# A change to a kernel

A Trainium2 kernel in raw Bass. Each change is traced through the code before it is run; then its result is given, and at the end why.

## The inputs

From the reference program:

~~~python
D_MODEL = 1024
BATCH = 1
SEQ = 256
DEPTH = 1
DEC_BATCH = 1
DEC_SEQ = 1024
PAST_LEN = 128
A_HEADS = 8
A_HEAD_DIM = 64
A_WIDTH = A_HEADS * A_HEAD_DIM
A_CONV = 5
A_CHUNK = 64
B_GROUPS = ((128, 1), (512, 4), (2048, 16))
B_HEADS_PER_GROUP = 4
B_HEADS = B_HEADS_PER_GROUP * len(B_GROUPS)
B_HEAD_DIM = 64
B_WIDTH = B_HEADS * B_HEAD_DIM
B_OUT_WIDTH = B_HEADS_PER_GROUP * B_HEAD_DIM
B_BLOCK = 64
N_EXPERTS = 16
D_EXPERT = 1024
CAPACITY_FACTOR = 2
EPS = 1e-6
NEG = -1e30
SPLIT_POINTS = (3 * A_WIDTH,
                4 * A_WIDTH,
                4 * A_WIDTH + 2 * A_HEADS,
                4 * A_WIDTH + 4 * A_HEADS,
                4 * A_WIDTH + 4 * A_HEADS + 3 * B_WIDTH)
IN_WIDTH = 4 * A_WIDTH + 4 * A_HEADS + 3 * B_WIDTH + 2 * D_MODEL
kernel_name = "hybrid_deltanet_dilated_attn_ec_moe_encoder"
_drawn_inputs = setup_inputs
def setup_inputs(seed: int = 0) -> dict:
    key = jax.random.key(seed)
    ks = jax.random.split(key, 20)
    f32 = jnp.float32
    nrm = lambda k, shape, scale: jax.random.normal(k, shape, f32) * scale
    dt0 = jnp.exp(jax.random.uniform(ks[6], (DEPTH, 2, A_HEADS), f32, math.log(1e-3), math.log(1e-1)))
    return {
        "x_prompt": nrm(ks[0], (BATCH, SEQ, D_MODEL), 1.0),
        "x_sample": nrm(ks[1], (DEC_BATCH, DEC_SEQ, D_MODEL), 1.0),
        "norm_mix": 1.0 + nrm(ks[2], (DEPTH, D_MODEL), 0.02),
        "w_in": nrm(ks[3], (DEPTH, D_MODEL, IN_WIDTH), D_MODEL ** -0.5),
        "conv_w": nrm(ks[4], (DEPTH, A_CONV, 3 * A_WIDTH), A_CONV ** -0.5),
        "a_log": jnp.log(jax.random.uniform(ks[5], (DEPTH, 2, A_HEADS), f32, 1.0, 16.0)),
        "dt_bias": dt0 + jnp.log(-jnp.expm1(-dt0)),
        "a_norm": 1.0 + nrm(ks[7], (DEPTH, A_HEAD_DIM), 0.02),
        "w_proj_a": nrm(ks[8], (DEPTH, A_WIDTH, D_MODEL), A_WIDTH ** -0.5),
        "w_proj_b": nrm(ks[9], (DEPTH, B_OUT_WIDTH, D_MODEL), B_OUT_WIDTH ** -0.5),
        "w_out": nrm(ks[10], (DEPTH, D_MODEL, D_MODEL), D_MODEL ** -0.5),
        "norm_ffn": 1.0 + nrm(ks[11], (DEPTH, D_MODEL), 0.02),
        "w_router": nrm(ks[12], (DEPTH, D_MODEL, N_EXPERTS), D_MODEL ** -0.5),
        "w_gate": nrm(ks[13], (DEPTH, N_EXPERTS, D_MODEL, D_EXPERT), D_MODEL ** -0.5),
        "w_up": nrm(ks[14], (DEPTH, N_EXPERTS, D_MODEL, D_EXPERT), D_MODEL ** -0.5),
        "w_down": nrm(ks[15], (DEPTH, N_EXPERTS, D_EXPERT, D_MODEL), D_EXPERT ** -0.5),
        "norm_final": 1.0 + nrm(ks[16], (D_MODEL,), 0.02),
    }
def setup_inputs(seed=0):
    import zlib
    import numpy as np
    out = dict(_drawn_inputs(seed))
    spreads = {}
    factors = {'norm_mix': 2.969, 'a_norm': 4.656, 'norm_ffn': 3.375, 'norm_final': 2.861}
    for name, (base, spread) in spreads.items():
        noise = np.random.default_rng([zlib.crc32(name.encode()), seed]).standard_normal(out[name].shape)
        drawn = base * np.exp(spread * noise) if base else spread * noise
        out[name] = __import__('jax').numpy.asarray(drawn.astype(out[name].dtype))
    for name, factor in factors.items():
        out[name] = (out[name] * factor).astype(out[name].dtype)
    return out
~~~

## The kernel

This version passes the check below. Parts that the changes do not touch are left out, as marked.

~~~python
from contextlib import ExitStack, contextmanager
from dataclasses import dataclass
import numpy as np
import concourse.bass as bass
from concourse import mybir
ALU = mybir.AluOpType
ACT = mybir.ActivationFunctionType
F32 = mybir.dt.float32
U32 = mybir.dt.uint32
AX = mybir.AxisListType
P = 128
D = 1024
KT = D // P
TS, TP = 1024, 256
T = TS + TP
NT = T // P
# ... lines 17 to 20 left out
A_TILES = 12
TOK_COLS = 3360
TOK_BLOCK = 336
TOK_BLOCKS = TOK_COLS // TOK_BLOCK
@contextmanager
def signals(nc):
    held = []
    def signal(name):
        held.append(nc.alloc_semaphore(name))
# ... lines 30 to 33 left out
HEADS, HD = 8, 64
CH = 64
STEPS = T // CH
# ... lines 37 to 55 left out
        sb = lambda n, s, d=F32: ctx.enter_context(nc.sbuf_tensor(n, s, d))
        ps = lambda n, s: ctx.enter_context(nc.psum_tensor(n, s, F32))
        sem = ctx.enter_context(signals(nc))
# ... lines 59 to 140 left out
GROUPS = (1, 4, 16)
def phase_channels(nc, io, dr, nT, nT_lo, ident):
    with ExitStack() as ctx:
        sb = lambda n, s, d=F32: ctx.enter_context(nc.sbuf_tensor(n, s, d))
        ps = lambda n, s: ctx.enter_context(nc.psum_tensor(n, s, F32))
        sem = ctx.enter_context(signals(nc))
# ... lines 147 to 150 left out
        power = sb("ch_power", [P, A_TILES])
        headsum = sb("ch_headsum", [P, P])
# ... lines 153 to 186 left out
        with nc.Block() as block:
            @block.sync
            def _(sp):
# ... lines 190 to 198 left out
                def store(c, b):
                    sp.wait_ge(kn_done, c + 1)
                    for h in range(2):
                        part = slice(HD * h, HD * h + HD)
                        for lo, hi, at in ((0, S_STEPS, 0), (S_STEPS, STEPS, GAP - T)):
                            dst = dr["qkv_ch"][lo:hi, :, bass.ds(2 * c + h, 1), :].rearrange("n d h t -> d (n h) t")
                            sp.dma_start(dst, kn[part, b, lo * CH + at:hi * CH + at].rearrange("p (n t) -> p n t", t=CH)).then_inc(kn_out[b], 16)
# ... lines 206 to 215 left out
            def _(pool):
# ... lines 217 to 220 left out
                def store(c, b, i):
                    pool.wait_ge(tok_done, 3 * c + 3)
                    pool.dma_start(dr["qkv_tok"][:, bass.ds(c * P, P)].rearrange("(t p) c -> p t c", p=P), tok[:, b]).then_inc(tok_out[b], 16)
# ... lines 224 to 282 left out
            def _(act):
# ... lines 284 to 325 left out
                def permute(c, b, dilation, j):
# ... lines 327 to 330 left out
                    length = (TS if j < 2 else TP) // dilation
# ... lines 332 to 351 left out
            def _(dve):
# ... lines 353 to 366 left out
                def convolve(c, b):
# ... lines 368 to 370 left out
                    for j in range(CONV):
# ... lines 372 to 374 left out
                        else:
                            dve.wait_ge(conv_step, CONV * c + j)
                            dve.scalar_tensor_tensor(out=conv[:], in0=raw[:, b, j:j + GAP], scalar=tap, in1=conv[:],
                                                     op0=ALU.mult, op1=ALU.add).then_inc(conv_step, 1)
# ... lines 379 to 390 left out
GH = 4
WIN = 2 * P
OUT_W = GH * HD + 2 * GH
V_ROWS = QK_COLS
UNIT_HEADS = [2 * (s % 2) + s // 2 for s in range(GH)]
LOADED_AHEAD = 3
UNITS = 3 * NT
ORDER = (*range(TS // P, NT), *range(TS // P))
V_RING = 5
V_BLOCKS = NT + 2
def v_blocks(n):
    low = n if ORDER[n] >= TS // P else n + 1
    return low, low + 1
def bias_of(t, g):
# ... lines 405 to 411 stand in the diff
        sem = ctx.enter_context(signals(nc))
# ... lines 413 to 419 stand in the diff
        negmax = sb("at_negmax", [P, 2, GH])
        stage = sb("at_stage", [P, LOADED_AHEAD, 3, OUT_W])
# ... lines 422 to 431 stand in the diff
        max_done = sem("at_max_done")
        neg_done = sem("at_neg_done")
        exp_done = sem("at_exp_done")
# ... lines 435 to 439 left out
        def places_of(t):
            tile = ORDER[t]
            prompt = tile >= TS // P
# ... lines 443 to 445 left out
            for g, f in enumerate(GROUPS):
                length = n // f
                rows = dr["att_out"][first:first + n, g * OUT_W:(g + 1) * OUT_W].rearrange("(t f) c -> f t c", f=f)
                if length >= P:
                    phase, at = (tile * P) // length, (tile * P) % length
                    out.append((rows[phase, at:at + P, :], (slice(0, P), g)))
                else:
                    for x in range(P // length):
                        out.append((rows[tile * (P // length) + x], (slice(x * length, (x + 1) * length), g)))
# ... lines 455 to 480 stand in the diff
                def store(t):
                    for rows, part in places_of(t):
                        sp.wait_ge(row_done, 3 * t + part[1] + 1)
                        sp.dma_start(rows, stage[part[0], t % LOADED_AHEAD, part[1], :]).then_inc(stored[t % LOADED_AHEAD], 16)
                for t in range(NT):
# ... lines 486 to 501 stand in the diff
                def score(u):
                    t, g = u // 3, u % 3
                    b = t % LOADED_AHEAD
                    pe.wait_ge(qk_loaded[b][g], 32 * (t // LOADED_AHEAD + 1))
                    if u >= 2:
                        pe.wait_ge(biased, u - 1)
                    for h in range(GH):
                        rows = slice(HD * (h % 2), HD * (h % 2) + HD)
# ... lines 510 to 520 left out
                def weigh(u):
# ... lines 522 to 525 left out
                    blocks = v_blocks(t)
# ... lines 527 to 544 left out
            def _(act):
                def rows_out(u):
                    t, g = u // 3, u % 3
                    act.wait_ge(weighed, u + 1)
                    act.copy(stage[:, t % LOADED_AHEAD, g, 0:GH * HD], values[:, u % 2, 0:GH * HD]).then_inc(row_done, 1)
# ... lines 550 to 554 left out
                def exponentials(u):
                    t, g = u // 3, u % 3
                    b = t % LOADED_AHEAD
# ... lines 558 to 560 left out
                    act.activation(negmax[:, u % 2, :], stage[:, b, g, GH * HD:GH * HD + GH], ACT.Copy, scale=-1.0).then_inc(neg_done, 1)
                    act.wait_ge(neg_done, u + 1)
                    if u >= 3:
                        act.wait_ge(turned_done, u - 2)
                    for slot, h in enumerate(UNIT_HEADS):
# ... lines 566 to 571 stand in the diff
                    if 0 <= u - 2 < UNITS:
                        turned_out(u - 2)
                    if u < UNITS:
                        exponentials(u)
            @block.vector
            def _(dve):
                def maxima(u):
# ... lines 579 to 590 stand in the diff
                    top = stage[:, b, g, GH * HD:GH * HD + GH]
                    dve.tensor_reduce(top.rearrange("p (j r) -> p r j", r=2), s[:, u % 2].rearrange("p (r j) c -> p r j c", r=2), AX.X, ALU.max).then_inc(max_done, 1)
                def turned_out(u):
                    dve.wait_ge(turned_done, u + 1)
# ... lines 595 to 597 left out
                for u in range(UNITS + 2):
                    if u < UNITS:
                        maxima(u)
# ... lines 601 to 623 stand in the diff
    return s, (S_STEPS + STEPS if prompt else S_STEPS) - 1 - s
def bc_head(a, n=HD):
    return a.unsqueeze(2).to_broadcast([P, NH, n])
BETA_AT, ALPHA_AT, V_AT, Z_AT, GATE_AT = 0, 16, 32, 800, 1312
COLS = 5 * HEADS
GROUP_COUNT = TOK_BLOCKS * NT
def step_at(s):
    return 21 + 15 * s // 4
def phase_tokens(nc, io, dr, nT, nT_lo, ident):
    with ExitStack() as ctx:
        sb = lambda n, s, d=F32: ctx.enter_context(nc.sbuf_tensor(n, s, d))
        ps = lambda n, s: ctx.enter_context(nc.psum_tensor(n, s, F32))
        sem = ctx.enter_context(signals(nc))
# ... lines 637 to 641 left out
        stage = sb("tk_stage", [P, 2, NT, TOK_BLOCK])
        bias = sb("dc_bias", [P, 2, HEADS])
        rate = sb("dc_rate", [P, 2, HEADS])
        tri = sb("dc_tri", [P, 3, P])
# ... lines 646 to 653 left out
        rows = sb("sc_rows", [P, 2, 2 * NH, CH])
        cols = sb("sc_cols", [P, 2, 5, NH])
# ... lines 656 to 658 left out
        causal = sb("sc_causal", [P, CH])
        own = sb("sc_own", [P, CH // BLK])
# ... lines 661 to 668 left out
        stored = [sem(f"tk_stored{b}") for b in range(2)]
        mm_done = sem("tk_mm_done")
        copied = {0: sem("tk_copied_act"), 1: sem("tk_copied_dve")}
# ... lines 672 to 680 left out
        qk_loaded = [sem(f"sc_qk_loaded{b}") for b in range(2)]
# ... lines 682 to 688 left out
        decay_done = sem("sc_decay_done")
        bdecay_done = sem("sc_bdecay_done")
        qt_done = sem("sc_qt_done")
# ... lines 692 to 697 stand in the diff
        halves = (slice(0, HD), slice(HD, P))
        def chunks_of(s):
            return places(s, s >= S_STEPS)
# ... lines 701 to 703 left out
        with nc.Block() as block:
            @block.sync
            def _(sp):
                def load_weights(c):
                    if c >= 1:
# ... lines 709 to 714 stand in the diff
                def store_decay():
                    sp.wait_ge(a_step, 9)
                    sp.dma_start(dr["cols"].rearrange("(t p) c -> p t c", p=P), dcols[:].rearrange("p t d k h -> p t (d k h)")).then_inc(dc_out, 16)
# ... lines 718 to 720 left out
                def load_step(s):
                    b = s % 2
                    if s == 0:
                        sp.wait_ge(dc_out, 48)
                    if s >= 2:
                        sp.wait_ge(prod_done, s - 1)
                        sp.wait_ge(qt_done, s - 1)
                        sp.wait_ge(growth_done, s - 1)
                        sp.wait_ge(bdecay_done, s - 1)
                    for d, chunk in enumerate(chunks_of(s)):
                        half = halves[d]
                        sp.dma_start(rows[half, b], dr["rows"][d, chunk:chunk + 1].rearrange("n r t -> (n r) t").partition_broadcast(HD)).then_inc(rows_loaded[b], 16)
                        sp.dma_start(cols[half, b].rearrange("p k h -> p (k h)"), dr["cols"][chunk * CH:chunk * CH + CH, COLS * d:COLS * d + COLS]).then_inc(rows_loaded[b], 16)
                        sp.dma_start(qk[half, b], dr["qkv_ch"][chunk, :, 0:2 * NH, :]).then_inc(qk_loaded[b], 16)
# ... lines 735 to 744 left out
                sp.dma_start(bias[:].rearrange("p d h -> p (d h)"), io["dt_bias"].partition_broadcast(P)).then_inc(dc_loaded, 16)
                sp.dma_start(rate[:].rearrange("p d h -> p (d h)"), io["a_log"].partition_broadcast(P)).then_inc(dc_loaded, 16)
                sp.dma_start(tri[:], io["tri"]).then_inc(dc_loaded, 16)
                sp.dma_start(causal[:], io["causal"]).then_inc(const_in, 16)
                sp.dma_start(own[:], io["own_block"]).then_inc(const_in, 16)
                for n in SLOTS_N:
# ... lines 751 to 757 stand in the diff
                    for s in due(n, -2):
# ... lines 759 to 766 stand in the diff
            def _(pool):
                pool.memset(zero, 0.0).then_inc(zeroed, 1)
                pool.wait_ge(zeroed, 1)
                for r in (0, PAD + TS, 2 * PAD + TS + TP):
                    pool.dma_start(dr["v_att"][:, r:r + PAD, :].rearrange("g p c -> p g c"), zero).then_inc(pads_built, 16)
                pool.wait_ge(stored[0], 32)
                pool.wait_ge(stored[1], 16)
                for g_, f in enumerate(GROUPS):
                    for base, at, length in ((PAD, 0, TS), (2 * PAD + TS, TS, TP)):
# ... lines 776 to 781 left out
            def _(pe):
                def multiply(n):
# ... lines 784 to 787 left out
                    if n >= BANKS:
                        pe.wait_ge(copied[t % 2], n // 2 - 1)
# ... lines 790 to 877 left out
            def _(dve):
# ... lines 879 to 954 left out
                def diagonal(s, done):
                    b = s % 2
                    blocks = laq[:, b, 0].rearrange("p h (k c) -> p h k c", c=BLK)
# ... lines 958 to 987 left out
INV_P = 80
AT_ONCE = 3
def transfers(count, r):
    return len(range(r, count, AT_ONCE))
PROBLEMS = NH
def inversion(nc, io, dr, sem, spare):
    pairs = [spare[0:INV_P, n:n + 2].rearrange("p s k c -> p s (k c)") for n in range(0, HELD, 2)]
# ... lines 995 to 1001 stand in the diff
    out = [sem(f"iv_out{r}") for r in range(AT_ONCE)]
# ... lines 1003 to 1021 stand in the diff
                m = BLK - 1 - n if d == 0 else n
                rows, known = (slice(0, m), slice(m, BLK)) if d == 0 else (slice(m + 1, BLK), slice(0, m + 1))
                shape = [INV_P, PROBLEMS, BLK - 1 - n, n + 1]
                t = term[:, d, 0:shape[1] * shape[2] * shape[3]].rearrange("p (q r c) -> p q r c", q=shape[1], r=shape[2])
                if n:
                    engine.wait_ge(rows_done, 2 * (n - 1) + d + 1)
                engine.tensor_tensor(t, over(u, d, slice(None), rows)[:, :, :, m].unsqueeze(3).to_broadcast(shape), over(x, d, known, slice(m, m + 1))[:, :, 0].unsqueeze(2).to_broadcast(shape),
                                     ALU.mult).then_inc(terms_done, 1)
                updates.append((over(x, d, known, rows), t))
            for d, (dst, t) in enumerate(updates):
                engine.wait_ge(terms_done, 2 * n + d + 1)
                engine.tensor_tensor(dst, dst, t, ALU.add).then_inc(rows_done, 1)
        engine.wait_ge(rows_done, 2 * (BLK - 1))
        for d in range(2):
            engine.tensor_copy(xt[:, d], x[:, d].rearrange("p r q c -> p c q r")).then_inc(turned, 1)
        engine.wait_ge(turned, 2)
        for form, src in ((0, xt), (1, x)):
            for n, (d, k, rows) in enumerate(parts):
                n += form * len(parts)
                if n >= AT_ONCE:
                    engine.wait_ge(out[n % AT_ONCE], 16 * (n // AT_ONCE))
# ... lines 1043 to 1049 stand in the diff
        body(c, c % RING, c // RING, False)
    with engine.Fori(1, S_STEPS // RING) as i:
        for b in range(RING):
            body(RING * i + b, b, i, False)
    for c in range(S_STEPS, STEPS):
        body(c, c % RING, c // RING, True)
LOADED_EARLY = 2
# ... lines 1057 to 1065 stand in the diff
        tok = chunk * CH
        engine.dma_start(kv[half].rearrange("p k h c -> p (k h c)"), dr["qkv_tok"][bass.ds(tok, CH), NH * HD:]).then_inc(loaded, 16)
        engine.dma_start(cols[half].rearrange("p k h -> p (k h)"), dr["cols"][bass.ds(tok, CH), COLS * d:COLS * d + COLS]).then_inc(loaded, 16)
@dataclass
class EarlyLoads:
    la: list
    blk: list
    kv: list
    cols: list
    masks: tuple
    const_in: object
    loaded: list
    def start(self, engine, io, dr):
# ... lines 1079 to 1085 stand in the diff
    masks = sb("dl_mask16", [P, CH]), sb("dl_mask32", [P, CH]), sb("dl_spread", [P, CH]), sb("dl_eye64", [P, HD])
    return EarlyLoads(**of, masks=masks, const_in=nc.alloc_semaphore("dl_const_in"), loaded=[nc.alloc_semaphore(f"dl_loaded{b}") for b in range(LOADED_EARLY)])
def phase_delta(nc, io, dr, begun, load_ahead):
    with ExitStack() as ctx:
        sb = lambda n, s, d=F32: ctx.enter_context(nc.sbuf_tensor(n, s, d))
        ps = lambda n, s: ctx.enter_context(nc.psum_tensor(n, s, F32))
        sem = ctx.enter_context(signals(nc))
        la = [*begun.la, *(sb(f"dl_la{r}", DELTA_SHAPES["la"]) for r in range(LOADED_EARLY, RING))]
        blk = [*begun.blk, *(sb(f"dl_blk{r}", DELTA_SHAPES["blk"]) for r in range(LOADED_EARLY, RING))]
        kv = [*begun.kv, *(sb(f"dl_kv{r}", DELTA_SHAPES["kv"]) for r in range(LOADED_EARLY, RING))]
        cols = [*begun.cols, *(sb(f"dl_cols{r}", DELTA_SHAPES["cols"]) for r in range(LOADED_EARLY, RING))]
# ... lines 1097 to 1108 left out
        mask16, mask32, spread, eye64 = begun.masks
# ... lines 1110 to 1115 left out
        loaded = [*begun.loaded, *(sem(f"dl_loaded{b}") for b in range(LOADED_EARLY, RING))]
        stored = [sem(f"dl_stored{b}") for b in range(2)]
# ... lines 1118 to 1126 left out
        with nc.Block() as block:
            @block.sync
            def _(sp):
                def load(s, b, i, prompt):
                    if early(s, LOADED_EARLY):
# ... lines 1132 to 1138 stand in the diff
                        sp.dma_start(dr["o_delta"][d, bass.ds(chunk * CH, CH), :], ostage[HD * d:HD * d + HD, b % 2].rearrange("p h c -> p (h c)")).then_inc(stored[b % 2], 16)
                def turn(s, b, i, prompt):
                    load(s, b, i, prompt)
                    if isinstance(s, int) and s == S_STEPS:
                        load_ahead(sp)
                    if not early(s, 3):
                        store(s - 3, b + 1, prompt and s - 3 >= S_STEPS)
# ... lines 1146 to 1148 left out
                for b in range(2):
                    sp.wait_ge(stored[b], 32 * STEPS // 2)
            @block.gpsimd
            def _(pool):
                pool.wait_ge(const_in, 64)
                def prepare(s, b, i, prompt):
                    pool.wait_ge(loaded[b], 16 * LOADS * (i + 1))
                    if not early(s, RING):
                        pool.wait_ge(os_done, s - RING + 1)
                    for form, dst, ready in ((0, x, x_ready), (1, xt, xt_ready)):
                        pool.tensor_tensor(dst[:, b].rearrange("p h (k c) -> p h k c", c=BLK), blk[b][:, form].unsqueeze(2).to_broadcast([P, NH, CH // BLK, BLK]),
                                           spread[:].rearrange("p (k c) -> p k c", c=BLK).unsqueeze(1).to_broadcast([P, NH, CH // BLK, BLK]), ALU.mult).then_inc(ready, 1)
                    pool.tensor_tensor(bg[:, b], cols[b][:, 0, :], cols[b][:, 1, :], ALU.mult).then_inc(bg_done, 1)
                    pool.tensor_tensor(rhs[:, b, :, 0, :], kv[b][:, 1], bc_head(cols[b][:, 0, :]), ALU.mult)
                    pool.wait_ge(bg_done, s + 1)
                    pool.tensor_tensor(rhs[:, b, :, 1, :], kv[b][:, 0], bc_head(bg[:, b]), ALU.mult).then_inc(rhs_ready, 1)
                    pool.tensor_tensor(la[b][:, KD], kv[b][:, 0], bc_head(cols[b][:, 2, :]), ALU.mult)
                    pool.tensor_tensor(ei[:, b], eye64[:].unsqueeze(1).to_broadcast([P, NH, HD]), bc_head(cols[b][:, 3, :]), ALU.mult).then_inc(prepared, 1)
# ... lines 1167 to 1286 left out
            def _(dve):
# ... lines 1288 to 1304 left out
                def carried(s, b):
# ... lines 1306 to 1309 left out
                    dve.tensor_tensor(paired(qeb[:]), paired(la[b][:, QT]), mq[:, :, :, 0, :], ALU.subtract).then_inc(mq_out, 1)
# ... lines 1311 to 1323 left out
def delta_constants():
    i = np.arange(P)
    d, r, c = (i[:, None] // CH), i[:, None] % CH, np.arange(CH)[None]
    causal = np.where(np.where(d == 0, c >= r, c <= r), 0.0, -1e30)
    own = r // BLK == np.arange(CH // BLK)[None]
    def below(n):
        pair = r // (2 * n) == c // (2 * n)
        fwd = pair & (d == 0) & (r % (2 * n) >= n) & (c % (2 * n) < n)
# ... lines 1332 to 1339 stand in the diff
HALF = 512
MIXER_WEIGHTS = 4
def shared_weights(nc, ctx, io):
    held = ctx.enter_context(nc.sbuf_tensor("weights", [P, HELD, KT, PIECE], F32))
    wide = [held[:, n:n + 2].rearrange("p s k c -> p (s k c)").rearrange("p (k c) -> p k c", c=D) for n in range(0, HELD, 2)]
    mixer = wide[0], wide[1][:, 0:2], wide[2:]
    mixer_ready = nc.alloc_semaphore("mixer_weights_ready")
    w_loaded = [nc.alloc_semaphore(f"expert_weights_{n}_loaded") for n in range(HELD)]
    def load_mixer(engine):
        rows = lambda w: w.rearrange("(k p) c -> p k c", p=P)
        for dst, src in ((mixer[0], rows(io["w_proj_a"])), (mixer[1], rows(io["w_proj_b"])),
                         (mixer[2][0], rows(io["w_out"])[:, 0:4]), (mixer[2][1], rows(io["w_out"])[:, 4:])):
            engine.dma_start(dst, src).then_inc(mixer_ready, 16)
    def load_expert(engine):
        for n in range(HELD):
            engine.dma_start(held[:, n], io["w_expert"][0, n]).then_inc(w_loaded[n], 16)
# ... lines 1356 to 1360 left out
def phase_merge(nc, io, dr, ident, weights, weights_ready, load_ahead):
    with ExitStack() as ctx:
        sb = lambda n, s, d=F32: ctx.enter_context(nc.sbuf_tensor(n, s, d))
        ps = lambda n, s: ctx.enter_context(nc.psum_tensor(n, s, F32))
        sem = ctx.enter_context(signals(nc))
# ... lines 1366 to 1403 left out
        S = {n: sem(f"mg_{n}") for n in (
            "osum", "sq", "sumsq", "ln_on", "rstd_on", "on1", "on2", "silu", "on_done", "m1", "m2", "dm", "eatt", "ed", "den", "rden", "wgt", "wv", "ob_done",
            "sig", "on_turned", "on_t", "y_done", "ga", "gb", "mixed", "mix_turned", "mix_t", "out_done", "x2", "sqx", "ln_x", "rstd_x", "hn", "hn_turned", "hn_t",
            "logits", "lmax", "lneg", "lexp", "lrec", "aff", "sample_turned", "prompt_turned", "afft", "merge", "const", "eps")}
# ... lines 1408 to 1415 left out
        with nc.Block() as block:
# ... lines 1417 to 1613 left out
            def _(dve):
# ... lines 1615 to 1619 left out
                def gated(t, h):
                    b, cols, n = t % 2, slice(h * 512, h * 512 + 512), 2 * t + h + 1
# ... lines 1622 to 1661 left out
                def residual(t, h):
                    b, cols = t % 2, slice(h * 512, h * 512 + 512)
# ... lines 1664 to 1697 left out
                    afft_step(dve.tensor_copy(afft[HALVES["prompt"], 0:TP], y[HALVES["prompt"], 1, 0:TP]))
                def eight_best(r):
                    rows = slice(0, 32 + EXPERTS) if r < ROUNDS - PROMPT_ROUNDS else slice(0, 64 + EXPERTS)
                    cols = slice(8 * r, 8 * r + 8)
# ... lines 1702 to 1737 left out
                dve.tensor_scalar(idx[HALVES["prompt"], CAP_S - CAP_P:], idx[HALVES["prompt"], CAP_S - CAP_P:], TS, None, ALU.add)
# ... lines 1739 to 1753 left out
PIECE = 2 * P
PIECES = [(kind, j) for j in range(4) for kind in ("gate", "up")] + [("down", j) for j in range(4)]
NP = len(PIECES)
HELD = 8
# ... lines 1758 to 1761 left out
        sb = lambda n, s, d=F32: ctx.enter_context(nc.sbuf_tensor(n, s, d))
        ps = lambda n, s: ctx.enter_context(nc.psum_tensor(n, s, F32))
        sem = ctx.enter_context(signals(nc))
# ... lines 1765 to 2124 left out
def phase_final(nc, io, dr, y):
    with ExitStack() as ctx:
        sb = lambda n, s, d=F32: ctx.enter_context(nc.sbuf_tensor(n, s, d))
        sem = ctx.enter_context(signals(nc))
# ... lines 2129 to 2132 left out
        loaded = [sem("fn_loaded_a"), sem("fn_loaded_b")]
        gain_in = sem("fn_gain_in")
        sumsq, mean_done, inv_done, rstd_done, y_done, out = (sem(f"fn_{n}") for n in ("sumsq", "mean", "inv", "rstd", "y", "out"))
        H = NT // 2
        tiles = lambda a, h: a[h * H * P:(h + 1) * H * P].rearrange("(t p) c -> p t c", p=P)
        with nc.Block() as block:
# ... lines 2139 to 2159 left out
            def _(dve):
                dve.wait_ge(gain_in, 16)
                for h in range(2):
                    cols = slice(h * H, h * H + H)
                    dve.wait_ge(sumsq, H * (h + 1))
                    dve.tensor_scalar(ss[:, 1, cols], ss[:, 0, cols], 1.0 / D, EPS, ALU.mult, ALU.add).then_inc(mean_done, 1)
                    dve.wait_ge(mean_done, h + 1)
                    dve.reciprocal(ss[:, 1, cols], ss[:, 1, cols]).then_inc(inv_done, 1)
                    dve.wait_ge(rstd_done, h + 1)
                    for t in range(h * H, h * H + H):
                        dve.scalar_tensor_tensor(out=xall[:, t, :], in0=xall[:, t, :], scalar=ss[:, 2, t:t + 1], in1=gain[:], op0=ALU.mult, op1=ALU.mult).then_inc(y_done, 1)
def layer(nc, io, y):
    dram = lambda n, s, d=F32: nc.dram_tensor(n, s, d, kind="Internal").ap()
    dr = dict(
        qkv_ch=dram("qkv_ch", [STEPS, HD, A_TILES * P // HD, CH]), qkv_tok=dram("qkv_tok", [T, A_TILES * P]),
        qk_att=dram("qk_att", [A_TILES * P, QK_COLS]), proj_tok=dram("proj_tok", [T, TOK_COLS]),
        cols=dram("cols", [T, 2 * COLS]), rows=dram("rows", [2, STEPS, 2 * HEADS, CH]),
# ... lines 2177 to 2181 left out
    with nc.sbuf_tensor("identity", [P, P], F32) as ident:
        with nc.sbuf_tensor("normed", [P, KT, T], F32R) as normed, nc.sbuf_tensor("normed_rest", [P, KT, T], F32R) as normed_lo:
            phase_norm(nc, io, normed, normed_lo, ident)
            phase_channels(nc, io, dr, normed, normed_lo, ident)
            phase_tokens(nc, io, dr, normed, normed_lo, ident)
        with ExitStack() as ctx:
# ... lines 2188 to 2194 stand in the diff
        phase_final(nc, io, dr, y)
def constants():
    i = np.arange(P)
    same = i[:, None] // CH == i[None] // CH
    tri = np.stack([same & (i[:, None] <= i[None]), same & (i[:, None] >= i[None]), same], 1)
# ... lines 2200 to 2206 stand in the diff
    w_in = a["w_in"][0]
    qkv_a = A_TILES * P
    qk_b = 2 * 3 * GH * HD
    z_at, z_end = qkv_a, qkv_a + TOK_COLS - (3 * GH * HD + 2 * D)
    v_at, gate_at = z_end + qk_b, z_end + qk_b + 3 * GH * HD
    return dict(
        x=np.concatenate([a["x_sample"][0], a["x_prompt"][0]]),
        norm_mix=a["norm_mix"], norm_ffn=a["norm_ffn"], norm_final=a["norm_final"].reshape(1, D), a_norm=a["a_norm"],
        w_ch=tiled(np.concatenate([w_in[:, :qkv_a], w_in[:, z_end:z_end + qk_b]], 1), P),
# ... lines 2216 to 2221 left out
def kernel(**inputs):
# ... lines 2223 to 2226 left out
    io = {n[3:]: nc.dram_tensor(n, a.shape, mybir.dt.from_np(a.dtype), kind="ExternalInput").ap() for n, a in arrays.items()}
# ... lines 2228 to 2231 left out
~~~

## The check

Each version is built for the chip and then run in the instruction-level simulator with its race detector on. The run must end, and the outputs must be finite and agree with the reference within bounds. A version can fail by a data race, a semaphore race, a deadlock, NaN or inf, wrong values, a read of memory that it has not written, or a refusal by the build. The simulator fills memory that was never written with NaN and refuses most reads of bytes that still belong to an earlier tile.

## Change 1, to the kernel above

~~~diff
--- before.py
+++ after.py
@@ -405,7 +405,7 @@
     if t >= TS // P:
         return (0 if t == TS // P else 2, 6, 7)[g]
     return ((0 if t == 0 else 2 if t == TS // P - 1 else 1), 3 + t % 2, 5)[g]
-def phase_attention(nc, io, dr, ident, spare, delta_loads):
+def phase_attention(nc, io, dr, ident, spare, begun):
     with ExitStack() as ctx:
         sb = lambda n, s, d=F32: ctx.enter_context(nc.sbuf_tensor(n, s, d))
         ps = lambda n, s: ctx.enter_context(nc.psum_tensor(n, s, F32))
@@ -413,7 +413,8 @@
         q = sb("at_q", [P, LOADED_AHEAD, 3, 2, P])
         k = sb("at_k", [P, LOADED_AHEAD, 3, 2, WIN])
         v = sb("at_v", [P, V_RING, 3, GH * HD])
-        bias = sb("at_bias", [P, BIASES, GH * WIN])
+        distance = spare[:, HELD - 1].rearrange("p k c -> p (k c)").rearrange("p (n c) -> p n c", n=BIASES)
+        bias = sb("at_bias", [P, BIASES, GH, WIN])
         s = sb("at_s", [P, 2, GH, WIN])
         p = sb("at_p", [P, 3, GH, WIN])
         pt = sb("at_pt", [P, 2, 2, GH, P])
@@ -422,10 +423,12 @@
         scores = ps("at_scores", [P, 2, 2, 2, WIN])
         turned = ps("at_turned", [P, 2, GH, P])
         values = ps("at_values", [P, 2, 512])
-        invert, blocks_out = inversion(nc, io, dr, sem, spare)
+        identities, invert, blocks_out = inversion(nc, io, dr, sem, spare)
         qk_loaded = [[sem(f"at_qk_loaded{b}_{g}") for g in range(3)] for b in range(LOADED_AHEAD)]
         v_loaded = [sem(f"at_v_loaded{r}") for r in range(V_RING)]
-        bias_loaded = [sem(f"at_bias_loaded{n}") for n in range(BIASES)]
+        distance_loaded = [sem(f"at_distance_loaded{n}") for n in range(BIASES)]
+        bias_act = [sem(f"at_bias_act{n}") for n in range(BIASES)]
+        bias_pool = [sem(f"at_bias_pool{n}") for n in range(BIASES)]
         stored = [sem(f"at_stored{b}") for b in range(LOADED_AHEAD)]
         scored = sem("at_scored")
         biased = sem("at_biased")
@@ -455,26 +458,31 @@
             return out
         def stores_before(t):
             return sum(16 * len(places_of(x)) for x in range(t % LOADED_AHEAD, t, LOADED_AHEAD))
+        FIRST_TABLES = [bias_of(ORDER[0], g) for g in range(3)]
+        OTHER_TABLES = []
+        for tile in ORDER:
+            for g in range(3):
+                if bias_of(tile, g) not in FIRST_TABLES + OTHER_TABLES:
+                    OTHER_TABLES.append(bias_of(tile, g))
         with nc.Block() as block:
             @block.sync
             def _(sp):
                 rows = dr["qk_att"].rearrange("(s g p) c -> p s g c", s=2, p=P)
                 vrows = dr["v_att"].rearrange("g r c -> r g c")
-                first_use = {}
-                for t in range(NT):
-                    for g in range(3):
-                        first_use.setdefault(bias_of(ORDER[t], g), (t, g))
                 def load(t):
                     b, tile = t % LOADED_AHEAD, ORDER[t]
                     if t >= LOADED_AHEAD:
                         sp.wait_ge(weighed, 3 * (t - LOADED_AHEAD + 1))
                     q0 = P * tile + PAD + (PAD if tile >= TS // P else 0)
                     for g in range(3):
-                        for n in range(BIASES):
-                            if first_use[n] == (t, g):
-                                sp.dma_start(bias[:, n], io["att_bias"][n]).then_inc(bias_loaded[n], 16)
+                        if t == 0:
+                            n = FIRST_TABLES[g]
+                            sp.dma_start(distance[:, n], io["att_distance"][n]).then_inc(distance_loaded[n], 16)
                         sp.dma_start(q[:, b, g], rows[:, 0, 2 * g:2 * g + 2, q0:q0 + P]).then_inc(qk_loaded[b][g], 16)
                         sp.dma_start(k[:, b, g], rows[:, 1, 2 * g:2 * g + 2, q0 - PAD:q0 - PAD + WIN]).then_inc(qk_loaded[b][g], 16)
+                    if t == 0:
+                        for n in OTHER_TABLES:
+                            sp.dma_start(distance[:, n], io["att_distance"][n]).then_inc(distance_loaded[n], 16)
                     for h, m in enumerate(v_blocks(t)):
                         if t == 0 or m > v_blocks(t - 1)[1]:
                             sp.dma_start(v[:, m % V_RING], vrows[q0 - PAD + h * P:q0 - PAD + h * P + P]).then_inc(v_loaded[m % V_RING], 16)
@@ -486,16 +494,31 @@
                     load(t)
                     if t >= LOADED_AHEAD:
                         store(t - LOADED_AHEAD)
-                for stored_part, count in blocks_out:
-                    sp.wait_ge(stored_part, count)
-                delta_loads(sp)
-                for t in range(NT - LOADED_AHEAD, NT):
-                    store(t)
+                store(NT - 3)
+                begun.start(sp, io, dr)
+                store(NT - 2)
+                for blocks_stored, count in blocks_out:
+                    sp.wait_ge(blocks_stored, count)
+                begun.blocks(sp, dr)
+                store(NT - 1)
                 for t in range(NT, NT + LOADED_AHEAD):
                     sp.wait_ge(stored[t % LOADED_AHEAD], stores_before(t))
             @block.gpsimd
             def _(pool):
-                pool.wait_ge(qk_loaded[0][2], 32)
+                identities(pool)
+                for n in FIRST_TABLES:
+                    pool.wait_ge(distance_loaded[n], 16)
+                    for slot in range(2, GH):
+                        pool.tensor_scalar(bias[:, n, slot, :], distance[:, n], -slope_of(n, slot), None, ALU.mult).then_inc(bias_pool[n], 1)
+                for n in OTHER_TABLES:
+                    pool.wait_ge(distance_loaded[n], 16)
+                    for slot in range(GH):
+                        pool.tensor_scalar(bias[:, n, slot, :], distance[:, n], -slope_of(n, slot), None, ALU.mult).then_inc(bias_pool[n], 1)
+                for n in FIRST_TABLES:
+                    pool.wait_ge(bias_act[n], 2)
+                    pool.wait_ge(bias_pool[n], GH - 2)
+                for n in OTHER_TABLES:
+                    pool.wait_ge(bias_pool[n], GH)
                 invert(pool)
             @block.tensor
             def _(pe):
@@ -566,6 +589,10 @@
                         e = act.activation(p[:, u % 3, slot, :], s[:, u % 2, slot, :], ACT.Exp, bias=negmax[:, u % 2, h:h + 1],
                                            accum_out=stage[:, b, g, GH * HD + GH + h:GH * HD + GH + h + 1])
                     e.then_inc(exp_done, 1)
+                for n in FIRST_TABLES:
+                    act.wait_ge(distance_loaded[n], 16)
+                    for slot in range(2):
+                        act.activation(bias[:, n, slot, :], distance[:, n], ACT.Copy, scale=-slope_of(n, slot)).then_inc(bias_act[n], 1)
                 for u in range(UNITS + 3):
                     if 0 <= u - 3:
                         rows_out(u - 3)
@@ -579,12 +606,16 @@
                     t, g = u // 3, u % 3
                     b = t % LOADED_AHEAD
                     n = bias_of(ORDER[t], g)
-                    dve.wait_ge(bias_loaded[n], 16)
+                    if n in FIRST_TABLES:
+                        dve.wait_ge(bias_act[n], 2)
+                        dve.wait_ge(bias_pool[n], GH - 2)
+                    else:
+                        dve.wait_ge(bias_pool[n], GH)
                     dve.wait_ge(scored, u + 1)
                     if u >= 2:
                         dve.wait_ge(exp_done, u - 1)
                     dve.scalar_tensor_tensor(out=s[:, u % 2].rearrange("p h c -> p (h c)"), in0=scores[:, u % 2].rearrange("p a j c -> p (a j c)"), scalar=HD ** -0.5,
-                                             in1=bias[:, n], op0=ALU.mult, op1=ALU.add).then_inc(biased, 1)
+                                             in1=bias[:, n].rearrange("p h c -> p (h c)"), op0=ALU.mult, op1=ALU.add).then_inc(biased, 1)
                     dve.wait_ge(biased, u + 1)
                     if g == 0 and t >= LOADED_AHEAD:
                         dve.wait_ge(stored[b], stores_before(t))
@@ -601,23 +632,23 @@
                     if 0 <= u - 2:
                         turned_out(u - 2)
 BIASES = 8
-def attention_bias():
-    slopes = (2.0 ** (-8.0 * np.arange(1, 13) / 12)).astype(np.float32)
-    out = np.full((NT, P, 3, GH, WIN), -1e30, np.float32)
+PICKED = ((0, 0), (1, 0), (TS // P - 1, 0), (0, 1), (1, 1), (0, 2), (TS // P, 1), (TS // P, 2))
+SLOPES = [float(x) for x in (2.0 ** (-8.0 * np.arange(1, 13) / 12)).astype(np.float32)]
+def slope_of(n, slot):
+    return SLOPES[PICKED[n][1] * GH + UNIT_HEADS[slot]]
+def attention_distances():
     qi = np.arange(P)[:, None]
     delta = np.arange(WIN)[None, :] - PAD - qi
-    for t in range(NT):
+    out = []
+    for t, g in PICKED:
         n, tile = (TS, t) if t < TS // P else (TP, t - TS // P)
-        for g, f in enumerate(GROUPS):
-            length = n // f
-            qpos = tile * P + qi
-            kpos = qpos + delta
-            valid = (np.abs(delta) <= 64) & (kpos >= 0) & (kpos < n) & (kpos // length == qpos // length)
-            for slot, h in enumerate(UNIT_HEADS):
-                b = -slopes[g * GH + h] * (np.abs(delta) * f).astype(np.float32)
-                out[t, :, g, slot, :] = np.where(valid, b, np.float32(-1e30))
-    picked = ((0, 0), (1, 0), (TS // P - 1, 0), (0, 1), (1, 1), (0, 2), (TS // P, 1), (TS // P, 2))
-    return np.stack([out[t, :, g] for t, g in picked]).reshape(BIASES, P, GH * WIN)
+        f = GROUPS[g]
+        length = n // f
+        qpos = tile * P + qi
+        kpos = qpos + delta
+        valid = (np.abs(delta) <= 64) & (kpos >= 0) & (kpos < n) & (kpos // length == qpos // length)
+        out.append(np.where(valid, (np.abs(delta) * f).astype(np.float32), np.float32(1e33)))
+    return np.stack(out)
 BLK = 16
 NH = HEADS
 def places(s, prompt):
@@ -692,6 +723,7 @@
         at_done = sem("sc_at_done")
         lt_done = sem("sc_lt_done")
         diag_done = sem("sc_diag_done")
+        last_stored = sem("tk_last_stored")
         bc = lambda a: a.rearrange("p d h -> p (d h)").unsqueeze(1).to_broadcast([P, NT, 2 * HEADS])
         flat = lambda a: a.rearrange("p t d h -> p t (d h)")
         ba = stage[:, 0, :, BETA_AT:BETA_AT + 4 * HEADS].rearrange("p t (k h) -> p t k h", k=4)
@@ -709,6 +741,13 @@
                         sp.wait_ge(w_split, PARTS * c)
                     sp.dma_start(wbuf[:], io["w_tok"][c]).then_inc(w_ready, 16)
                 def store_block(c):
+                    if c == TOK_BLOCKS - 1:
+                        for pair in range(NT // 2):
+                            for parity in range(2):
+                                sp.wait_ge(copied[parity], NT // 2 * c + pair + 1)
+                            rows = slice(2 * pair * P, 2 * (pair + 1) * P)
+                            sp.dma_start(dr["proj_tok"][rows, c * TOK_BLOCK:].rearrange("(t p) c -> p t c", p=P), stage[:, c % 2, 2 * pair:2 * pair + 2]).then_inc(last_stored, 16)
+                        return
                     for parity in range(2):
                         sp.wait_ge(copied[parity], NT // 2 * (c + 1))
                     sp.dma_start(dr["proj_tok"][:, c * TOK_BLOCK:(c + 1) * TOK_BLOCK].rearrange("(t p) c -> p t c", p=P), stage[:, c % 2]).then_inc(stored[c % 2], 16)
@@ -751,7 +790,7 @@
                     c, t = n // NT, n % NT
                     if t == 8 and c + 2 < TOK_BLOCKS:
                         load_weights(c + 2)
-                    if t == 1 and c >= 1:
+                    if t == 1 and 1 <= c < TOK_BLOCKS:
                         store_block(c - 1)
                     if n == 18:
                         store_decay()
@@ -759,8 +798,11 @@
                         load_step(s)
                     for s in due(n, 3):
                         store_step(s)
+                store_block(TOK_BLOCKS - 1)
                 for b in range(2):
-                    sp.wait_ge(stored[b], 16 * TOK_BLOCKS // 2)
+                    sp.wait_ge(stored[b], 16 * len(range(b, TOK_BLOCKS - 1, 2)))
+                sp.wait_ge(last_stored, 16 * NT // 2)
+                for b in range(2):
                     sp.wait_ge(laq_stored[b], 16 * STEPS // 2)
                     sp.wait_ge(diag_stored[b], 16 * STEPS // 2)
             @block.gpsimd
@@ -995,7 +1037,7 @@
     u, x, xt = (a.rearrange("p d (r q c) -> p d r q c", r=BLK, q=PROBLEMS) for a in pairs[:3])
     term = pairs[3]
     loaded = [sem(f"iv_loaded{r}") for r in range(AT_ONCE)]
-    negated = sem("iv_negated")
+    cleared, diagonal_set = sem("iv_cleared"), sem("iv_diagonal_set")
     terms_done = sem("iv_terms_done")
     rows_done = sem("iv_rows_done")
     turned = sem("iv_turned")
@@ -1003,19 +1045,19 @@
     parts = [(d, k, slice(STEPS * k, STEPS * k + STEPS)) for d in range(2) for k in range(CH // BLK)]
     blocks_of = lambda a, d, k: a.rearrange("s (d k r) c -> s d k (r c)", d=2, k=CH // BLK)[:, d, k]
     over = lambda a, d, cols, rows: a[:, d, rows, :, cols].rearrange("p r q c -> p q r c")
+    def identities(engine):
+        engine.memset(x[:], 0.0).then_inc(cleared, 1)
+        engine.wait_ge(cleared, 1)
+        for r in range(BLK):
+            engine.memset(x[:, :, r, :, r], 1.0).then_inc(diagonal_set, 1)
     def program(engine):
         for n, (d, k, rows) in enumerate(parts):
             if n >= AT_ONCE:
                 engine.wait_ge(loaded[n % AT_ONCE], 16 * (n // AT_ONCE))
             engine.dma_start(u[rows, d].rearrange("p r q c -> p (r q c)"), blocks_of(dr["diag"], d, k)).then_inc(loaded[n % AT_ONCE], 16)
-        for d in range(2):
-            n = len(parts) + d
-            engine.wait_ge(loaded[n % AT_ONCE], 16 * (n // AT_ONCE))
-            engine.dma_start(x[:, d].rearrange("p r q c -> p (r q c)"), io["blk_ident"].partition_broadcast(INV_P)).then_inc(loaded[n % AT_ONCE], 16)
+        engine.wait_ge(diagonal_set, BLK)
         for r in range(AT_ONCE):
-            engine.wait_ge(loaded[r], 16 * transfers(len(parts) + 2, r))
-        engine.tensor_scalar(u[:], u[:], -1.0, None, ALU.mult).then_inc(negated, 1)
-        engine.wait_ge(negated, 1)
+            engine.wait_ge(loaded[r], 16 * transfers(len(parts), r))
         for n in range(BLK - 1):
             updates = []
             for d in range(2):
@@ -1043,7 +1085,7 @@
                 engine.dma_start(blocks_of(dr["blocks"][form], d, k), src[rows, d].rearrange("p r q c -> p (r q c)")).then_inc(out[n % AT_ONCE], 16)
         for r in range(AT_ONCE):
             engine.wait_ge(out[r], 16 * transfers(2 * len(parts), r))
-    return program, [(out[r], 16 * transfers(2 * len(parts), r)) for r in range(AT_ONCE)]
+    return identities, program, [(out[r], 16 * transfers(2 * len(parts), r)) for r in range(AT_ONCE)]
 RING = 4
 def ring_steps(engine, body):
     for c in range(RING):
@@ -1057,9 +1099,10 @@
 LOADS = 7
 LT, AT, QT, KD = range(4)
 DELTA_SHAPES = dict(la=[P, 4, NH, CH], blk=[P, 2, NH, BLK], kv=[P, 2, NH, HD], cols=[P, 5, NH])
-def load_step(engine, dr, la, blk, kv, cols, loaded, s, prompt):
+def load_blocks(engine, dr, blk, loaded, s):
     for form in range(2):
         engine.dma_start(blk[:, form].rearrange("p h c -> p (h c)"), dr["blocks"][form, bass.ds(s, 1)].rearrange("s r c -> (s r) c")).then_inc(loaded, 16)
+def load_step(engine, dr, la, kv, cols, loaded, s, prompt):
     engine.dma_start(la[:, 0:3].rearrange("p k h c -> p (k h c)"), dr["laq"][bass.ds(s, 1)].rearrange("a p c -> (a p) c")).then_inc(loaded, 16)
     for d, chunk in enumerate(places(s, prompt)):
         half = slice(HD * d, HD * d + HD)
@@ -1079,7 +1122,10 @@
         for dst, name in zip(self.masks, ("mask16", "mask32", "spread", "eye64")):
             engine.dma_start(dst[:], io[name]).then_inc(self.const_in, 16)
         for s in range(LOADED_EARLY):
-            load_step(engine, dr, self.la[s], self.blk[s], self.kv[s], self.cols[s], self.loaded[s], s, False)
+            load_step(engine, dr, self.la[s], self.kv[s], self.cols[s], self.loaded[s], s, False)
+    def blocks(self, engine, dr):
+        for s in range(LOADED_EARLY):
+            load_blocks(engine, dr, self.blk[s], self.loaded[s], s)
 def early_loads(nc, ctx):
     sb = lambda n, shape: ctx.enter_context(nc.sbuf_tensor(n, shape, F32))
     of = {n: [sb(f"dl_{n}{r}", shape) for r in range(LOADED_EARLY)] for n, shape in DELTA_SHAPES.items()}
@@ -1132,7 +1178,8 @@
                         return
                     if not early(s, RING):
                         sp.wait_ge(os_done, s - RING + 1)
-                    load_step(sp, dr, la[b], blk[b], kv[b], cols[b], loaded[b], s, prompt)
+                    load_blocks(sp, dr, blk[b], loaded[b], s)
+                    load_step(sp, dr, la[b], kv[b], cols[b], loaded[b], s, prompt)
                 def store(s, b, prompt):
                     sp.wait_ge(o_out, s + 1)
                     for d, chunk in enumerate(places(s, prompt)):
@@ -1332,8 +1379,8 @@
         bwd = pair & (d == 1) & (r % (2 * n) < n) & (c % (2 * n) >= n)
         return -(fwd | bwd).astype(np.float32)
     f = lambda a: np.ascontiguousarray(a, np.float32)
-    return dict(causal=f(causal), own_block=f(own), mask16=f(below(16)), mask32=f(below(32)), spread=f(r // BLK == c // BLK),
-                eye64=f(r == c), blk_ident=f(np.broadcast_to(np.eye(BLK)[:, None, :], (BLK, PROBLEMS, BLK)).reshape(1, -1)))
+    return dict(causal=f(causal), own_block=f(-own.astype(np.float32)), mask16=f(below(16)), mask32=f(below(32)), spread=f(r // BLK == c // BLK),
+                eye64=f(r == c))
 EXPERTS = 16
 CAP_S, CAP_P = 2 * TS // EXPERTS, 2 * TP // EXPERTS
 SLOTS = CAP_S + CAP_P
@@ -2188,7 +2235,7 @@
             mixer, mixer_ready, load_mixer, held, w_loaded, load_expert = shared_weights(nc, ctx, io)
             with ExitStack() as delta_ctx:
                 begun = early_loads(nc, delta_ctx)
-                phase_attention(nc, io, dr, ident, held, lambda engine: begun.start(engine, io, dr))
+                phase_attention(nc, io, dr, ident, held, begun)
                 phase_delta(nc, io, dr, begun, load_mixer)
             phase_merge(nc, io, dr, ident, mixer, mixer_ready, load_expert)
             phase_experts(nc, io, dr, ident, held, w_loaded)
@@ -2200,7 +2247,7 @@
     power = np.zeros((P, A_TILES))
     power[:, :2 * NH * HD // P] = -0.5
     f = lambda a: np.ascontiguousarray(a, np.float32)
-    return dict(ident=f(np.eye(P)), tri=f(tri), norm_power=f(power), headsum=f(same), att_bias=attention_bias(), **delta_constants())
+    return dict(ident=f(np.eye(P)), tri=f(tri), norm_power=f(power), headsum=f(same), att_distance=f(attention_distances()), **delta_constants())
 def laid_out(inputs):
     a = {n: np.asarray(v) for n, v in inputs.items()}
     tiled = lambda w, width: np.ascontiguousarray(w.reshape(KT, P, -1, width).transpose(2, 1, 0, 3))
~~~

### Trace

1. Hunks in order.
- The `phase_attention` signature takes `begun`.
- `distance` is a view of `spare[:, HELD - 1]`, and `bias` becomes `[P, BIASES, GH, WIN]`.
- `inversion` returns three values. `distance_loaded`, `bias_act` and `bias_pool` replace `bias_loaded`.
- `FIRST_TABLES` and `OTHER_TABLES` appear, and `load(0)` brings distances into `distance`.
- The SP tail interleaves the last stores with `begun.start` and `begun.blocks`.
- Pool runs `identities`, builds tables, then inverts. ACT builds slots 0 and 1 of the first tables. DVE has new waits and a flattened `in1`.
- Host code makes `PICKED`, `SLOPES` and `attention_distances`.
- In `phase_tokens` the last block is stored in five pieces on `last_stored`; the loop guard and final waits change.
- `inversion`: `x` is set by memset, and the negation is removed.
- `load_step` is split into `load_blocks` and `load_step`, with callers changed. `own_block` is negated, `blk_ident` is dropped, and `att_distance` replaces `att_bias`.

2. Does `distance` fit and have the right shape? With `HELD = 8`, `KT = 8` and `PIECE = 256`, slot 7 holds 2048 floats per partition, and 8 tables of `WIN = 256` are 2048. The real `bias` is 8*4*256 floats, exactly the old size. The only growth is in semaphores: 16 more here, one more for the `iv_` pair and one in tokens. The full total is not printed, but the printed attention lists are below the 256 on the core, of which some are reserved.

3. Which inversion tensors share slot 7? `pairs` takes slots (0,1), (2,3), (4,5), (6,7), so `u` is 0-1, `x` is 2-3, `xt` is 4-5, and `term = pairs[3]` is 6-7. `term[:, 1]` lies over `distance`. `identities` touches only slots 2-3 while the distances arrive, so it is clear. Term writes occur only in `invert(pool)`. Before that Pool waits `bias_act[n]` for 2 for n in the first tables, covering ACT's reads, and `bias_pool` for 2 or 4, covering its own. The distance DMAs are covered by `distance_loaded[n]`, 16 for every table. DVE never reads `distance`. The overlay is ordered on both sides.

4. Are all eight tables built? `ORDER` is 8, 9, 0..7. Tile 8 gives (0, 6, 7). Tile 9 gives (2, 6, 7), which adds 2. Tile 0 gives (0, 3, 5), adding 3 and 5; tile 1 gives (1, 4, 5), adding 1 and 4. The later tiles bring nothing new, tile 7 being (2, 4, 5). `OTHER_TABLES = [2, 3, 5, 1, 4]`, so with the first three all eight are present. First tables: ACT writes slots 0 and 1, Pool slots 2 and 3. Others: Pool writes all four. No byte of `bias` read by DVE is unwritten.

5. Can a DVE wait pass early? `bias_act[n]` gets two increments, all from ACT, and the wait is 2. `bias_pool[n]` gets two for a first table (wait 2) and four for another (wait `GH` = 4). Every wait asks for the final value, each from one engine. `distance_loaded[n]` has one DMA and a wait for the full 16. No other increment can fill any of them.

6. Could this cycle? SP issues the three first distances in `load(0)` with no wait, then the other five in the same call. ACT waits only on those before its unit loop. Besides its own earlier work, Pool waits only on distances and on ACT's table work, which itself waits only on distances. DVE waits on both. At the tail, t = 9 calls `store(6)`, then SP stores 7, 8 and 9. The `blocks_out` wait sits between 8 and 9; Pool's program depends on nothing SP does later. The finishing waits on `stored[1]`, `stored[2]`, `stored[0]` for t = 10, 11, 12 count those same stores. There is no cycle.

7. Are the values the same? `UNIT_HEADS` is [0, 2, 1, 3]; old slot s used `slopes[g * GH + h]`, and `slope_of` picks `PICKED[n][1] * GH + UNIT_HEADS[slot]`. Table 6 has g = 1 and table 7 has g = 2, as `bias_of` expects for prompt tiles. Masked entries become -1e33 times a slope between 2^-8 and about 0.63, so from about -3.9e30 to -6.3e32: finite in fp32, and the exponential gives 0. Delta 0 is valid in every row, so the maximum is an ordinary score. ACT's table work is `Copy` with a constant scale, the form already used for `negmax`; both operands of each new Pool operation are in SBUF, which GpSimd may access.

8. `identities`: old `blk_ident` was 1 where r == c for each q. The memset of `x[:, :, r, :, r]` for 16 values of r sets the same elements in both directions. Pool waits `cleared` before the ones, and `program` waits `diagonal_set` for 16 before reading. The full view is contiguous and has the same shape as the `u[:]` operand that a Pool `tensor_scalar` took. The eight u loads give `transfers(8, r)` = 3, 3, 2, so final waits of 48, 48, 32 agree with increments. The removed wait on `qk_loaded[0][2]` guarded no operand in this path: `u` comes from `dr["diag"]`, written in the earlier phase.

9. Negation: `u` was multiplied by -1 after loading; now `own_block` carries the sign. `own` feeds `diagonal`, whose body is left out. If it multiplies the blocks by the mask and sums, `dr["diag"]` is negated exactly and `u` matches, zeros differing only in sign. The printed lines cannot show another use of `own`; the only printed reader of `dr["diag"]` is the inversion.

10. Tokens, blocks 0..8: c = 9, t = 1 stores block 8; n = 101 no longer stores block 9, which follows the loop. `stored[0]` gets blocks 0, 2, 4, 6, 8 = 80 and `stored[1]` gets 1, 3, 5, 7 = 64. The waits are 16*5 and 16*4. Pool's waits of 32 and 16 concern blocks 0, 2 and 1, unchanged.

11. Last block pieces: pair 0 waits `copied[parity]` for 46, pair 4 for 50. Group n = 90 + 2*pair is number 45 + pair + 1 on its parity, and `copied[t % 2]` is waited in the same scale by `multiply`. Each piece is `[128, 2, 336]` on both sides, columns 3024..3359. Five pieces give 80, and `16 * NT // 2` = 80. The stage half is 1 and no later block rewrites it.

12. Early loads: `start` now runs before the inversion's outputs are waited on. Does it read them? Its `load_step` touches `laq`, `qkv_tok` and `cols`, all from before this phase, and writes tensors from `early_loads` that alias neither `spare` nor the attention buffers. Among the early loads, `dr["blocks"]` is read only by `begun.blocks`, after the full `blocks_out` counts 96, 80, 80. Per step: two block loads, one `laq`, four halves, so 7 = `LOADS`; Pool waits 112. In the ring, `load` calls both functions after the `os_done` guard. Nothing reads part of a count in the printed lines.

13. Weighing: no fault was found in the printed code. The riskiest new access is `term[:, 1]` written over `distance`, closed by `pool.wait_ge(bias_act[n], 2)` and the `bias_pool` waits ahead of `invert(pool)`. What remains uncertain is the unprinted use of `own`, where a surprise would show as wrong values. The forecast is a pass.

Verdict before the run: it passes the check (chance of passing: 88 in 100).

### Result

The version passed the check. It also gave the right result on a Trainium2 chip.

## Why change 1 passed

A near version failed with a data race:

~~~text
RaceCondition: Single-core race (core 0)
WRITE(weights) without proper synchronization with prior op READ(weights) which is Pool instruction #62, but this WRITE is only synchronized with Pool instructions through #59.
Prior Instruction I-6435 :  PL TensorScalarPtr out=[dt.float32@at_bias_set+768:[[8192, 128], [1, 256]]] in=[dt.float32@weights_set+14336:[[16384, 128], [1, 256]], -0.15749013423919678] op0=AluOpType.mult reverse0=False op1=AluOpType.bypass reverse1=False apply_transpose=False is_tensor_scalar_addr=False is_scalar_tensor_tensor=False is_tensor_tensor_scan=False negate_second_output=False  update:S[at_bias_pool0]++1
[cut]
~~~

From that version to this one:

~~~diff
--- before.py
+++ after.py
@@ -517,4 +517,7 @@
                 for n in FIRST_TABLES:
                     pool.wait_ge(bias_act[n], 2)
+                    pool.wait_ge(bias_pool[n], GH - 2)
+                for n in OTHER_TABLES:
+                    pool.wait_ge(bias_pool[n], GH)
                 invert(pool)
             @block.tensor
~~~

The change puts `distance` in slot 7 of `spare`, and `term = pairs[3]` covers slots 6 and 7, so the inversion's scratch writes land on the tables. At n = 0, `term[:, 1]` writes 8 * 15 * 1 = 120 floats from offset 7 * 2048 = 14336, inside table 0. Over all n the count `8 * (15 - n) * (n + 1)` is at most 512 floats, which is tables 0 and 1, so Pool's reads of those two tables must be over first.

The `bias_pool[n]` waits (`GH - 2` for a first table, `GH` for another) before `invert(pool)` ensure that. `bias_act[n]` covers only ACT's reads.

The near version lacked exactly those `bias_pool` waits. Its message names a Pool read at `weights_set+14336`, output `at_bias_set+768` (table 0, slot 3), updating `at_bias_pool0`, scale -0.1575 = -2^(-32/12). The writer is not named; likely it is the inversion's first write to `term[:, 1]`.

The rule that decides is the message's: a write must be synchronized with an earlier Pool read of the same bytes, and this holds even if, as inferred here, the writer is Pool itself. The Trainium skill's GPSIMD page says consecutive Pool instructions do not order different Q7 cores. Here both operands appear to start at partition 0, so each core meets its own partitions, and chip harm from the missing wait is doubtful; not run.

The trace in hindsight. The forecast was right. Step 3 decided it, naming the overlay of `term[:, 1]` on `distance` and both sets of waits; step 13 chose the same access as the riskiest. Recounting gives the same numbers: eight tables, input waits 48, 48, 32, output waits 96, 80, 80, stores 80 and 64, last-block waits 46 to 50, seven loads. Step 9 rested on the left-out use of `own` in `diagonal`, under an explicit "if"; the passing result settles that the sign is right. Step 2 left the semaphore and space totals unformed; the build settles them.

To carry over. When a buffer is laid over scratch that a later Pool program writes, check that Pool waits on its own earlier readers' semaphores too, besides those of the other engines.
